# A change to a kernel

A Trainium2 kernel in Tile. Each change is traced through the code before it is run; then its result is given, and at the end why.

## The inputs

From the reference program:

~~~python
D_MODEL = 2048
BATCH = 1
SEQ = 512
DEPTH = 1
N_MIXERS = 2
GRID_W = 64
N_HEADS = 16
HEAD_DIM = D_MODEL // N_HEADS
WIN_H_MAX = 8
WIN_W = 16
CONV_WIDTH = 31
D_FF = 4 * D_MODEL
N_CONV_LAYERS = (DEPTH + N_MIXERS - 1) // N_MIXERS
N_NA_LAYERS = DEPTH // N_MIXERS
NORM_EPS = 1e-5
kernel_name = "hybrid_conformer_natten_encoder"
_drawn_inputs = setup_inputs
def setup_inputs(seed: int = 0) -> dict:
    key = jax.random.key(seed)
    ks = jax.random.split(key, 24)
    def nrm(k, shape, scale):
        return jax.random.normal(k, shape, jnp.float32) * scale
    d = D_MODEL
    return {
        "x": nrm(ks[0], (BATCH, SEQ, d), 1.0),
        "norm_mix_g": 1.0 + nrm(ks[1], (DEPTH, d), 0.02),
        "norm_ffn_g": 1.0 + nrm(ks[2], (DEPTH, d), 0.02),
        "final_norm_g": 1.0 + nrm(ks[3], (d,), 0.02),
        "conv_w_pw1": nrm(ks[4], (N_CONV_LAYERS, d, 2 * d), d ** -0.5),
        "conv_b_pw1": nrm(ks[5], (N_CONV_LAYERS, 2 * d), 0.02),
        "conv_w_dw": nrm(ks[6], (N_CONV_LAYERS, CONV_WIDTH, d), CONV_WIDTH ** -0.5),
        "conv_b_dw": nrm(ks[7], (N_CONV_LAYERS, d), 0.02),
        "conv_ln_g": 1.0 + nrm(ks[8], (N_CONV_LAYERS, d), 0.02),
        "conv_ln_b": nrm(ks[9], (N_CONV_LAYERS, d), 0.02),
        "conv_w_pw2": nrm(ks[10], (N_CONV_LAYERS, d, d), d ** -0.5),
        "conv_b_pw2": nrm(ks[11], (N_CONV_LAYERS, d), 0.02),
        "na_w_qkv": nrm(ks[12], (N_NA_LAYERS, d, 3 * d), d ** -0.5),
        "na_b_qkv": nrm(ks[13], (N_NA_LAYERS, 3 * d), 0.02),
        "na_rpb": nrm(ks[14], (N_NA_LAYERS, N_HEADS, 2 * WIN_H_MAX - 1, 2 * WIN_W - 1), 0.1),
        "na_w_o": nrm(ks[15], (N_NA_LAYERS, d, d), d ** -0.5),
        "na_b_o": nrm(ks[16], (N_NA_LAYERS, d), 0.02),
        "ffn_w_up": nrm(ks[17], (DEPTH, d, D_FF), d ** -0.5),
        "ffn_w_down": nrm(ks[18], (DEPTH, D_FF, d), D_FF ** -0.5),
    }
def setup_inputs(seed=0):
    import zlib
    import numpy as np
    out = dict(_drawn_inputs(seed))
    spreads = {}
    factors = {'norm_mix_g': 4.394,
     'norm_ffn_g': 3.32,
     'final_norm_g': 8.683,
     'conv_b_pw1': 4.394,
     'conv_ln_g': 4.199,
     'conv_ln_b': 4.88,
     'conv_b_pw2': 3.203,
     'conv_b_dw': 7.13}
    for name, (base, spread) in spreads.items():
        noise = np.random.default_rng([zlib.crc32(name.encode()), seed]).standard_normal(out[name].shape)
        drawn = base * np.exp(spread * noise) if base else spread * noise
        out[name] = __import__('jax').numpy.asarray(drawn.astype(out[name].dtype))
    for name, factor in factors.items():
        out[name] = (out[name] * factor).astype(out[name].dtype)
    return out
~~~

## The kernel

This version passes the check below.

~~~python
from contextlib import ExitStack
import concourse.bass as bass
import concourse.tile as tile
from concourse import mybir
from concourse.masks import make_identity
from concourse._compat import with_exitstack
F32 = mybir.dt.float32
F32R = mybir.dt.float32r
AF = mybir.ActivationFunctionType
ALU = mybir.AluOpType
PSUM = bass.MemoryType.PSUM
P = 128
T = 512
D = 2048
DFF = 8192
NK = D // P
CW = 31
HALF = CW // 2
UW = T + CW - 1
EPS = 1e-5
C_GMIX, C_GFFN, C_GFIN, C_BA, C_BG, C_BDW, C_LNG, C_LNB, C_BPW2 = (16 * i for i in range(9))
HT = T // 2
EDGE = HT + 16
POOL_TAPS = [5, 6] * 7 + [9]
LAST_POOL, LAST_PE = (8, 9), (7, 8)
PE_TAPS = max(LAST_PE)
PRE = 2
SQ_ENG = "AAPAAPAAPAAPAAPA"
SHIFT_FROM = 4
WARM = 12
X_AT = (1, 2, 4)
PE_AT = (2, 4)
SPLIT_AT = (1, 4)
TAIL = (20, 6, 4, 2, 3)
LN_AT = ((0, 2, 1), (0, 3, 0), (0, 3, 2))
FF_CHUNK = 1024
FIN_POOL = (3, 7)
@with_exitstack
def conformer_layer(ctx: ExitStack, tc: tile.TileContext, xT, vecs, wdw, w1, w2, wup, wdn, outT):
    nc = tc.nc
    const = ctx.enter_context(tc.tile_pool(name="const", bufs=1))
    acts = ctx.enter_context(tc.tile_pool(name="acts", bufs=1))
    wpool = ctx.enter_context(tc.tile_pool(name="wpool", bufs=4))
    pp = ctx.enter_context(tc.tile_pool(name="pp", bufs=1, space=PSUM))
    ctx.enter_context(tc.manual_schedule(engines={mybir.EngineType.PE}))
    vec = const.tile([P, 144], F32, name="vec")
    wd = const.tile([P, NK, CW], F32, name="wd")
    ones = const.tile([P, P], F32, name="ones")
    nc.vector.memset(ones, 1.0)
    ident = const.tile([P, P], F32, name="ident")
    make_identity(nc, ident)
    tiny = const.tile([P, 1], F32, name="tiny")
    nc.scalar.activation(out=tiny, in_=ones[:, 0:1], func=AF.Sigmoid)
    invd = const.tile([P, 2], F32, name="invd")
    nc.vector.memset(invd[:, 0:1], 1.0 / D)
    nc.vector.memset(invd[:, 1:2], -1.0 / D)
    nmean = const.tile([P, P], F32, name="nmean")
    nc.vector.memset(nmean, -1.0 / P)
    mhalf = const.tile([P, 4], F32, name="mhalf")
    nc.vector.memset(mhalf, -0.5)
    def col(base, k):
        return vec[:, base + k : base + k + 1]
    pieces = []
    w1v = w1.rearrange("(k p) (s c) -> p s k c", p=P, s=2)
    for j in range(NK):
        for k in range(0, NK, 4):
            pieces.append((w1v[:, :, k : k + 4, j * P : (j + 1) * P], [P, 2, 4, P]))
    n_p1 = len(pieces)
    def wide(w, r0, c0):
        pieces.append((w[r0 : r0 + 2 * P, c0 : c0 + 512].rearrange("(k p) c -> p k c", p=P), [P, 2, 512]))
    for g in range(4):
        for k in range(0, NK, 2):
            wide(w2, k * P, g * 512)
    for c in range(DFF // FF_CHUNK):
        for g in range(FF_CHUNK // 512):
            for k in range(0, NK, 2):
                wide(wup, k * P, c * FF_CHUNK + g * 512)
        for g in range(4):
            for k in range(0, FF_CHUNK // P, 2):
                wide(wdn, c * FF_CHUNK + k * P, g * 512)
    raws, prepped = {}, {}
    state = {"raw": 0, "prep": 0}
    def fetch(upto):
        while state["raw"] < min(upto, len(pieces)):
            i = state["raw"]
            src, shape = pieces[i]
            r = wpool.tile(shape, F32, tag="wr", name=f"wr{i}")
            if len(shape) == 4:
                for s in range(2):
                    nc.sync.dma_start(out=r[:, s], in_=src[:, s])
            else:
                nc.sync.dma_start(out=r, in_=src)
            raws[i] = r
            state["raw"] += 1
    def split_hi(i):
        shape = pieces[i][1]
        r = raws[i]
        pool, bufs = (ph1, 1) if i == n_p1 else (wpool, 4)
        hi = pool.tile(shape, F32R, tag="wh", name=f"wh{i}", bufs=bufs)
        lo = pool.tile(shape, F32R, tag="wl", name=f"wl{i}", bufs=bufs)
        prepped[i] = (hi, lo)
        nc.scalar.copy(out=hi, in_=r)
    def split_lo(i, eng):
        r = raws.pop(i)
        hi, lo = prepped[i]
        eng.tensor_tensor(out=lo, in0=r, in1=hi.bitcast(F32), op=ALU.subtract)
    def prep(upto):
        fetch(upto + 2)
        while state["prep"] < min(upto, len(pieces)):
            i = state["prep"]
            state["prep"] += 1
            if i:
                split_hi(i)
                split_lo(i, nc.gpsimd if 1 < i < n_p1 else nc.vector)
                continue
            shape = pieces[i][1]
            r = raws.pop(i)
            hi, lo = (wpool.tile(shape, F32R, tag=t, name=f"{t}{i}") for t in ("wh", "wl"))
            for h in range(2):
                nc.scalar.copy(out=hi[:, h], in_=r[:, h])
                nc.vector.tensor_tensor(out=lo[:, h], in0=r[:, h], in1=hi[:, h].bitcast(F32), op=ALU.subtract)
            prepped[i] = (hi, lo)
    def mm3(out, wh, wl, xh, xl, start, stop, **kw):
        nc.tensor.matmul(out, lhsT=wh, rhs=xh, start=start, stop=False, **kw)
        nc.tensor.matmul(out, lhsT=wh, rhs=xl, start=False, stop=False, **kw)
        nc.tensor.matmul(out, lhsT=wl, rhs=xh, start=False, stop=stop, **kw)
    banks_of = {"mm": 4, "x": 3, "y": 1}
    def bank(tag, name):
        return pp.tile([P, T], F32, tag=tag, name=name, bufs=banks_of[tag])
    def diag(r, name, pool):
        n = r.shape[1]
        dg = pool.tile([P, 4, P], F32, tag="diag", name=f"dg_{name}", bufs=2 if pool is ph1 else 1)[:, 0:n]
        nc.vector.tensor_tensor(
            out=dg,
            in0=ident[:, None, :].to_broadcast([P, n, P]),
            in1=r[:, :, None].to_broadcast([P, n, P]),
            op=ALU.mult,
        )
        return dg
    def spread(dg, out, start=True):
        nc.tensor.matmul(
            out, lhsT=ones, rhs=dg.rearrange("p a b -> p (a b)"), start=start, stop=True, skip_group_check=True
        )
        return out
    def colsum(b, c0, parts, t0, n, first, last, neg=0):
        for i, part in enumerate(parts):
            for t in range(n):
                nc.tensor.matmul(
                    b[:, c0 + t : c0 + t + 1],
                    lhsT=part[:, t0 + t * P : t0 + (t + 1) * P],
                    rhs=invd[:, neg : neg + 1],
                    start=first and i == 0 and t == 0,
                    stop=last and i == len(parts) - 1,
                    skip_group_check=True,
                )
    def rms_scale(b, name, pool, n=4):
        ms = pool.tile([P, n], F32, tag=f"ms{n}", name=f"ms_{name}", bufs=2)
        nc.vector.tensor_scalar_add(out=ms, in0=b[:, 0:n], scalar1=EPS)
        r = pool.tile([P, n], F32, tag=f"rr{n}", name=f"rr_{name}", bufs=2)
        nc.gpsimd.tensor_tensor(out=r, in0=ms, in1=mhalf[:, 0:n], op=ALU.pow)
        return diag(r, name, pool)
    p1 = ExitStack()
    ph1 = p1.enter_context(tc.tile_pool(name="ph1", bufs=2, reuse_waits="tile"))
    warm = bank("y", "warm")
    for _ in range(WARM):
        nc.tensor.matmul(warm[:, 0:P], lhsT=ones, rhs=ones, start=True, stop=True)
    xg = [ph1.tile([P, 4, T], F32, tag=f"v{g}", name=f"x{g}", bufs=1) for g in range(4)]
    def load_x(k, n):
        nc.sync.dma_start(
            out=xg[k // 4][:, k % 4 : k % 4 + n, :],
            in_=xT[k * P : (k + n) * P].rearrange("(k p) t -> p k t", p=P),
        )
    nc.scalar.dma_start(out=vec, in_=vecs)
    load_x(0, 1)
    fetch(1)
    load_x(1, 1)
    load_x(2, 2)
    load_x(4, 2)
    fetch(2)
    load_x(6, 2)
    load_x(8, 4)
    fetch(3)
    load_x(12, 4)
    fetch(4)
    nc.sync.dma_start(out=wd, in_=wdw)
    ubuf = [ph1.tile([P, UW], F32, tag=f"u{i}", name=f"u{i}", bufs=1) for i in range(3)]
    for u in ubuf:
        nc.gpsimd.memset(u[:, 0:HALF], 0.0)
        nc.gpsimd.memset(u[:, HALF + T : UW], 0.0)
    def x_of(k):
        return xg[k // 4][:, k % 4, :]
    def split_scaled(pool, tag, name, src, g):
        hi = pool.tile([P, T], F32R, tag=tag[0], name=f"{name}h", bufs=1)
        lo = pool.tile([P, T], F32R, tag=tag[1], name=f"{name}l", bufs=1)
        nc.scalar.activation(out=hi, in_=src, func=AF.Copy, scale=g)
        nc.vector.scalar_tensor_tensor(
            out=lo, in0=src, scalar=g, in1=hi.bitcast(F32), op0=ALU.mult, op1=ALU.subtract
        )
        return hi, lo
    ah, al = [None] * NK, [None] * NK
    ssp = bank("x", "ssx")
    ss = ph1.tile([P, T], F32, tag="S", name="ss", bufs=1)
    for k in range(NK):
        if k % 4 == 2 or k == 0:
            prep(min((k + 2) // 4 + 1, 4))
        ah[k], al[k] = split_scaled(acts, (f"a{2 * k}", f"a{2 * k + 1}"), f"hx{k}", x_of(k), col(C_GMIX, k))
    for k in range(NK):
        sq = ph1.tile([P, T], F32, tag=("sq", "vt", "pc")[k % 3], name=f"sqx{k}")
        eng = SQ_ENG[k]
        if eng == "A":
            nc.scalar.activation(out=sq, in_=x_of(k), func=AF.Square)
        else:
            (nc.gpsimd if eng == "P" else nc.vector).tensor_mul(out=sq, in0=x_of(k), in1=x_of(k))
        if k == 0:
            nc.vector.tensor_copy(out=ssp, in_=sq)
        else:
            nc.vector.tensor_add(out=ss if k == NK - 1 else ssp, in0=sq, in1=ssp)
    def pw1(j, t0=0, n=T, more=False, hooks=None):
        pa, pg = bank("mm", f"pa{j}_{t0}")[:, 0:n], bank("mm", f"pg{j}_{t0}")[:, 0:n]
        for k in range(0, NK, 4):
            i = 4 * j + k // 4
            prep(min(i + 4, n_p1))
            wh, wl = prepped[i] if more else prepped.pop(i)
            for kk in range(4):
                if hooks and k + kk in hooks:
                    hooks[k + kk]()
                xh, xl = ah[k + kk][:, t0 : t0 + n], al[k + kk][:, t0 : t0 + n]
                for s, b in ((0, pa), (1, pg)):
                    mm3(b, wh[:, s, kk], wl[:, s, kk], xh, xl, k + kk == 0, k + kk == NK - 1)
        return pa, pg
    vg = [None] * 4
    box = {}
    def glu(j, pa, pg, t0=0):
        n = pa.shape[1]
        tg = ph1.tile([P, T], F32, tag="tg", name=f"tg{j}_{t0}", bufs=1)[:, 0:n]
        if j < PRE:
            nc.vector.tensor_mul(out=tg, in0=pg, in1=box["rmix"])
            pg = tg
        nc.scalar.activation(out=tg, in_=pg, func=AF.Sigmoid, bias=col(C_BG, j))
        if j < PRE:
            ta = ph1.tile([P, T], F32, tag="ta", name=f"ta{j}", bufs=1)
            nc.vector.tensor_mul(out=ta, in0=pa, in1=box["rmix"])
            pa = ta
        nc.vector.scalar_tensor_tensor(
            out=ubuf[j % 3][:, HALF + t0 : HALF + t0 + n],
            in0=pa,
            scalar=col(C_BA, j),
            in1=tg,
            op0=ALU.add,
            op1=ALU.mult,
        )
    def conv_parts(j, npool, t0=0, n=T, npe=0):
        u = ubuf[j % 3][:, t0 : t0 + n + CW - 1]
        vt = ph1.tile([P, T], F32, tag="vt", name=f"vt{j}_{t0}")[:, 0:n]
        if t0 == 0:
            box["chain"] = [bank("x", f"acc{j}_{i}") for i in range(2)]
        chain = [b[:, t0 : t0 + n] for b in box["chain"]]
        end = CW - npe
        pc = []
        def on_pool(c):
            pm = ph1.tile([P, T], F32, tag="pm", name=f"pm{j}_{t0}_{c}", bufs=3)[:, 0:n]
            if c == 0:
                nc.scalar.activation(
                    out=pm, in_=u[:, 0:n], func=AF.Identity, scale=wd[:, j, 0:1], bias=col(C_BDW, j)
                )
                pc.append(pm)
                return
            nc.scalar.activation(out=pm, in_=u[:, c : c + n], func=AF.Copy, scale=wd[:, j, c : c + 1])
            pn = ph1.tile([P, T], F32, tag="pc", name=f"pc{j}_{t0}_{c}")[:, 0:n]
            nc.gpsimd.tensor_add(out=pn, in0=pc[-1], in1=pm)
            pc.append(pn)
        def on_vector(c):
            acc = chain[(c - npool) % 2]
            src = acc
            if c == npool and j >= SHIFT_FROM:
                src = box["kb"][:, t0 : t0 + n]
            elif c < npool + 2:
                nc.vector.tensor_scalar_mul(out=acc, in0=u[:, c : c + n], scalar1=wd[:, j, c : c + 1])
                return
            nc.vector.scalar_tensor_tensor(
                out=acc if c < end - 1 else vt,
                in0=u[:, c : c + n],
                scalar=wd[:, j, c : c + 1],
                in1=src,
                op0=ALU.mult,
                op1=ALU.add,
            )
        def join():
            nc.vector.tensor_add(out=vt, in0=vt, in1=chain[(end - npool) % 2])
        return on_pool, on_vector, join, vt, pc
    def conv(j, npool):
        on_pool, on_vector, join, vt, pc = conv_parts(j, npool)
        for c in range(npool):
            on_pool(c)
        for c in range(npool, CW):
            on_vector(c)
        join()
        if j % 4 == 0:
            vg[j // 4] = ph1.tile([P, 4, T], F32, tag=f"v{j // 4}", name=f"v{j // 4}", bufs=1)
        nc.gpsimd.tensor_add(out=vg[j // 4][:, j % 4], in0=vt, in1=pc[-1])
    def conv_pe(acce, t0, n, i0, i1, npe):
        u = ubuf[(NK - 1) % 3]
        for i in range(i0, i1):
            c = CW - 1 - i
            nc.tensor.matmul(
                acce[:, t0 : t0 + n],
                lhsT=box["dgw"][:, i],
                rhs=u[:, t0 + c : t0 + c + n],
                start=i == 0,
                stop=i == npe - 1,
                skip_group_check=True,
            )
    def shift():
        box["kb"] = bank("y", "kb")
        nc.tensor.matmul(box["kb"], lhsT=nmean, rhs=vg[0][:, 0, :], start=True, stop=True)
    def sums(j):
        v = vg[j // 4][:, j % 4, :]
        if j < SHIFT_FROM:
            nc.vector.tensor_add(out=v, in0=v, in1=box["kb"])
        sq = ph1.tile([P, T], F32, tag="sq", name=f"sq{j}")
        nc.scalar.activation(out=sq, in_=v, func=AF.Square)
        box[j] = (v, sq)
        if j == NK - 2:
            return
        if j == 0:
            box["S"] = ph1.tile([P, T], F32, tag="S", name="S", bufs=1)
            box["Q"] = ph1.tile([P, T], F32, tag="Q", name="Q", bufs=1)
            nc.gpsimd.tensor_copy(out=box["S"], in_=v)
            nc.gpsimd.tensor_copy(out=box["Q"], in_=sq)
        else:
            nc.gpsimd.tensor_add(out=box["S"], in0=box["S"], in1=v)
            nc.gpsimd.tensor_add(out=box["Q"], in0=box["Q"], in1=sq)
    def x_sum():
        with tc.high_priority():
            b = bank("x", "cs_mix")
            colsum(b, 0, [ss], 0, 4, True, True)
            box["dg"] = rms_scale(b, "mix", ph1)
    def x_scale():
        with tc.high_priority():
            box["rbank"] = spread(box["dg"], bank("x", "sp_mix"))
            box["rmix"] = ph1.tile([P, T], F32, name="rmix", bufs=1)
            nc.scalar.copy(out=box["rmix"], in_=box["rbank"])
    for j in range(NK - 1):
        banks = pw1(j, hooks={X_AT[1]: x_sum, X_AT[2]: x_scale} if j == X_AT[0] else None)
        if j < PRE - 1:
            held = banks
            continue
        if j == PRE - 1:
            xn = ph1.tile([P, 3, T], F32, tag="xn", name="xn", bufs=1)
            for k in range(NK):
                t = xn[:, k % 3, :]
                if k % 2:
                    nc.gpsimd.tensor_mul(out=t, in0=x_of(k), in1=box["rmix"])
                else:
                    nc.vector.tensor_mul(out=t, in0=x_of(k), in1=box["rbank"])
                ah[k], al[k] = split_scaled(acts, (f"a{2 * k}", f"a{2 * k + 1}"), f"hn{k}", t, col(C_GMIX, k))
            if PRE == 2:
                glu(0, *held)
        glu(j, *banks)
        if j == 3:
            shift()
            for i in range(2):
                sums(i)
        if j >= 1:
            conv(j - 1, POOL_TAPS[j - 1])
            if j >= 3:
                sums(j - 1)
        if j == NK - 3:
            box["dgw"] = ph1.tile([P, PE_TAPS, P], F32, tag="xn", name="dgw", bufs=1)
            for i in range(PE_TAPS):
                c = CW - 1 - i
                nc.scalar.activation(out=box["dgw"][:, i], in_=ident, func=AF.Copy, scale=wd[:, NK - 1, c : c + 1])
    last = NK - 1
    halves = (slice(0, HT), slice(HT, T))
    banks_a = pw1(last, 0, EDGE, more=True)
    fetch(n_p1 + 5)
    state["prep"] = n_p1 + 5
    split_hi(n_p1)
    split_lo(n_p1, nc.vector)
    glu(last, *banks_a)
    conv(last - 1, POOL_TAPS[last - 1])
    sums(last - 1)
    banks_b = pw1(last, HT, HT)
    S, Q = box["S"], box["Q"]
    ordered = {mybir.EngineType.DVE, mybir.EngineType.Activation, mybir.EngineType.Pool}
    sqlast = ph1.tile([P, T], F32, tag="sq", name="sqlast")
    vlast = vg[last // 4][:, last % 4]
    mus = ph1.tile([P, T], F32, name="mus", bufs=1)
    sh = [acts.tile([P, T], F32R, tag=f"a{2 * k}", name=f"sh{k}") for k in range(NK)]
    sl = [acts.tile([P, T], F32R, tag=f"a{2 * k + 1}", name=f"sl{k}") for k in range(NK)]
    st = [{}, {}]
    def ln_sums(h):
        t0 = HT * h
        colsum(cols, 4 * h, [S, box[last - 1][0]], t0, 2, h == 0, False, 1)
        colsum(cols, 4 * h + 2, [Q, box[last - 1][1]], t0, 2, False, False)
    def ln_last(h):
        t0 = HT * h
        colsum(cols, 4 * h, [vlast], t0, 2, False, True, 1)
        colsum(cols, 4 * h + 2, [sqlast], t0, 2, False, True)
    def ln_square(h):
        nc.scalar.activation(out=sqlast[:, halves[h]], in_=vlast[:, halves[h]], func=AF.Square)
    def ln_diag_mean(h):
        st[h]["dm"] = diag(cols[:, 4 * h : 4 * h + 2], f"mu{h}", ph1)
    def ln_mean(h):
        b = rstd[:, 0:HT]
        spread(st[h]["dm"], b, h == 1)
        nc.scalar.copy(out=mus[:, halves[h]], in_=b)
    def ln_m2(h):
        st[h]["m2"] = ph1.tile([P, 2], F32, name=f"m2{h}", bufs=1)
        nc.scalar.activation(out=st[h]["m2"], in_=cols[:, 4 * h : 4 * h + 2], func=AF.Square)
    def ln_var(h):
        st[h]["var"] = ph1.tile([P, 2], F32, name=f"var{h}", bufs=1)
        nc.vector.tensor_sub(out=st[h]["var"], in0=cols[:, 4 * h + 2 : 4 * h + 4], in1=st[h]["m2"])
    def ln_guard(h):
        v = st[h]["var"]
        nc.vector.tensor_scalar(out=v, in0=v, scalar1=0.0, scalar2=EPS, op0=ALU.max, op1=ALU.add)
    def ln_power(h):
        st[h]["r"] = ph1.tile([P, 2], F32, name=f"lnr{h}", bufs=1)
        nc.gpsimd.tensor_tensor(out=st[h]["r"], in0=st[h]["var"], in1=mhalf[:, 0:2], op=ALU.pow)
    def ln_diag_scale(h):
        st[h]["dr"] = diag(st[h]["r"], f"lnr{h}", ph1)
    def ln_scale(h):
        spread(st[h]["dr"], scale_of[h], h == 1)
    tmp = {}
    def ln_a(k, h):
        t = ph1.tile([P, T], F32, tag=("pc", "tg")[k % 2], name=f"lt{k}_{h}", bufs=2 - k % 2)[:, 0:HT]
        nc.gpsimd.tensor_add(out=t, in0=vg[k // 4][:, k % 4, halves[h]], in1=mus[:, halves[h]])
        tmp["t", k, h] = t
    def ln_b(k, h):
        t = ph1.tile([P, T], F32, tag=("vt", "ta")[k % 2], name=f"lu{k}_{h}", bufs=2 - k % 2)[:, 0:HT]
        nc.vector.tensor_mul(out=t, in0=tmp["t", k, h], in1=scale_of[h])
        s = ph1.tile([P, HT], F32, tag="ls", name=f"ls{k}_{h}")
        nc.scalar.activation(out=s, in_=t, func=AF.Silu, scale=col(C_LNG, k), bias=col(C_LNB, k))
        nc.scalar.copy(out=sh[k][:, halves[h]], in_=s)
        tmp["s", k, h] = s
    def ln_c(k, h):
        nc.vector.tensor_sub(
            out=sl[k][:, halves[h]], in0=tmp["s", k, h], in1=sh[k][:, halves[h]].bitcast(F32)
        )
    def ln(k):
        t = ph1.tile([P, T], F32, tag="pc", name=f"lt{k}")
        nc.gpsimd.tensor_add(out=t, in0=vg[k // 4][:, k % 4], in1=mus)
        t2 = ph1.tile([P, T], F32, tag="vt", name=f"lu{k}")
        for h in range(2):
            nc.vector.tensor_mul(out=t2[:, halves[h]], in0=t[:, halves[h]], in1=scale_of[h])
        s = ph1.tile([P, T], F32, tag="pm", name=f"ls{k}", bufs=3)
        nc.scalar.activation(out=s, in_=t2, func=AF.Silu, scale=col(C_LNG, k), bias=col(C_LNB, k))
        nc.scalar.copy(out=sh[k], in_=s)
        nc.vector.tensor_sub(out=sl[k], in0=s, in1=sh[k].bitcast(F32))
    with tc.manual_schedule(engines=ordered):
        acc0, rstd = bank("mm", "acce0"), bank("x", "acce1")
        npool, npe = LAST_POOL[0], LAST_PE[0]
        on_pool, on_vector, join, vt, pc = conv_parts(last, npool, 0, HT, npe)
        npool1, npe1 = LAST_POOL[1], LAST_PE[1]
        on_pool1, on_vector1, join1, vt1, pc1 = conv_parts(last, npool1, HT, HT, npe1)
        taps = list(range(npool1, CW - npe1))
        def some(n):
            for _ in range(n):
                if taps:
                    on_vector1(taps.pop(0))
        for c in range(npool):
            on_pool(c)
            if c in SPLIT_AT:
                split_hi(n_p1 + 1 + SPLIT_AT.index(c))
        for c in range(npool, TAIL[0]):
            on_vector(c)
        conv_pe(acc0, 0, HT, 0, npe, npe)
        glu(last, *(b[:, EDGE - HT : HT] for b in banks_b), EDGE)
        some(1)
        cols = bank("y", "cols")
        scale_of = cols[:, HT:T], rstd[:, HT:T]
        ln_sums(0)
        conv_pe(rstd, HT, HT, 0, PE_AT[0], npe1)
        for c in range(TAIL[0], CW - npe - 2):
            on_vector(c)
        v = vlast[:, halves[0]]
        nc.vector.tensor_add(out=v, in0=pc[-1], in1=acc0[:, halves[0]])
        for c in range(CW - npe - 2, CW - npe):
            on_vector(c)
        join()
        nc.vector.tensor_add(out=v, in0=v, in1=vt)
        for c in range(5):
            on_pool1(c)
            if c == 2:
                split_hi(n_p1 + 3)
        ln_square(0)
        for c in range(5, TAIL[1]):
            on_pool1(c)
        some(TAIL[2])
        ln_last(0)
        conv_pe(rstd, HT, HT, PE_AT[0], PE_AT[1], npe1)
        ln_m2(0)
        ln_diag_mean(0)
        ln_var(0)
        ln_guard(0)
        ln_power(0)
        some(3)
        ln_mean(0)
        nc.scalar.activation(out=tiny, in_=ones[:, 0:1], func=AF.Silu)
        ln_sums(1)
        ln_diag_scale(0)
        ln_scale(0)
        conv_pe(rstd, HT, HT, PE_AT[1], npe1, npe1)
        ln_a(0, 0)
        ln_a(1, 0)
        for c in range(TAIL[1], npool1):
            on_pool1(c)
        some(TAIL[3])
        for k in range(0, 8, 2):
            if k < 6:
                ln_a(k + 2, 0)
                ln_a(k + 3, 0)
            ln_b(k, 0)
            ln_b(k + 1, 0)
            if k == 2:
                v = vlast[:, halves[1]]
                nc.vector.tensor_add(out=v, in0=pc1[-1], in1=rstd[:, halves[1]])
                some(99)
                ln_c(k, 0)
                join1()
                nc.vector.tensor_add(out=v, in0=v, in1=vt1)
                ln_square(1)
                ln_c(k + 1, 0)
            else:
                some(TAIL[4])
                ln_c(k, 0)
                ln_c(k + 1, 0)
            if k < 4:
                split_lo(n_p1 + 1 + k // 2, nc.vector)
        split_lo(n_p1 + 3, nc.gpsimd)
        split_hi(n_p1 + 4)
        split_lo(n_p1 + 4, nc.vector)
    def second_sums():
        ln_last(1)
        with tc.manual_schedule(engines=ordered):
            ln_m2(1)
            ln_diag_mean(1)
            ln_var(1)
            ln_guard(1)
            ln_power(1)
            ln_diag_scale(1)
    def second_mean():
        ln_mean(1)
    def second_scale():
        ln_scale(1)
        with tc.manual_schedule(engines=ordered):
            ln_a(0, 1)
            for k in range(8):
                if k < 7:
                    ln_a(k + 1, 1)
                ln_b(k, 1)
                if k:
                    ln_c(k - 1, 1)
            ln_c(7, 1)
        for k in range(8, NK):
            ln(k)
        p1.close()
    ng = {"n": 0}
    pi = {"i": n_p1}
    def group(nk, rows_hi, rows_lo, hooks=None, split=0):
        n = ng["n"]
        ng["n"] += 1
        banks = box["banks"] = [bank("mm" if n % 2 == 0 else "xxxy"[m], f"g{n}_{m}") for m in range(4)]
        i0 = pi["i"]
        pi["i"] += nk // 2
        spans = [(h * HT, HT, p) for h in range(2) for p in range(split)]
        spans += [(0, T, p) for p in range(split, nk // 2)]
        for t0, w, p in spans:
            prep(i0 + p + 3 if t0 or w == T else min(i0 + p + 3, i0 + split))
            wh, wl = prepped[i0 + p]
            tok = slice(t0, t0 + w)
            order = [(kk, m) for kk in range(2) for m in range(4)]
            if w < T:
                order = [(kk, m) for m in range(4) for kk in range(2)]
            for kk, m in order:
                if hooks and kk == 0 and (t0, p, m) in hooks:
                    hooks[t0, p, m]()
                k = 2 * p + kk
                c = slice(m * P, (m + 1) * P)
                mm3(
                    banks[m][:, tok],
                    wh[:, kk, c],
                    wl[:, kk, c],
                    rows_hi[k][:, tok],
                    rows_lo[k][:, tok],
                    k == 0 and t0 == 0,
                    k == nk - 1,
                    skip_group_check=split > 0,
                )
        return banks
    hT = []
    gh, gl = [], []
    Q2 = None
    for g in range(4):
        hooks = {}
        if g == 0:
            hooks = dict(zip(LN_AT, (second_sums, second_mean, second_scale)))
        banks = group(NK, sh, sl, hooks, split=4 if g == 0 else 0)
        if g == 0:
            ph2 = ctx.enter_context(tc.tile_pool(name="ph2", bufs=2, reuse_waits="tile"))
            for i in range(4):
                t = ph2.tile([P, 4, T], F32, tag=f"h{i}", name=f"h{i}", bufs=1)
                nc.sync.dma_start(out=t, in_=xT[i * 4 * P : (i + 1) * 4 * P].rearrange("(k p) t -> p k t", p=P))
                hT.append(t)
            Q2 = ph2.tile([P, T], F32, tag="Q2", name="Q2", bufs=1)
        for m in range(4):
            k = 4 * g + m
            h = hT[g][:, m, :]
            nc.vector.scalar_tensor_tensor(
                out=h, in0=banks[m], scalar=col(C_BPW2, k), in1=h, op0=ALU.add, op1=ALU.add
            )
            if g < 3:
                hi, lo = split_scaled(ph2, (f"b{2 * k}", f"b{2 * k + 1}"), f"g{k}", h, col(C_GFFN, k))
            else:
                hi, lo = split_scaled(acts, (f"a{16 + 2 * m}", f"a{17 + 2 * m}"), f"g{k}", h, col(C_GFFN, k))
            gh.append(hi)
            gl.append(lo)
            sq = ph2.tile([P, T], F32, tag="sq", name=f"sqh{k}")
            nc.scalar.activation(out=sq, in_=h, func=AF.Square)
            if k == 0:
                nc.gpsimd.tensor_copy(out=Q2, in_=sq)
            else:
                nc.gpsimd.tensor_add(out=Q2, in0=Q2, in1=sq)
    r2 = const.tile([P, T], F32, name="r2")
    def ffn_sum():
        b = bank("x", "cs_ffn")
        colsum(b, 0, [Q2], 0, 4, True, True)
        box["dg"] = rms_scale(b, "ffn", ph2)
    def ffn_scale():
        nc.scalar.copy(out=r2, in_=spread(box["dg"], bank("x", "sp_ffn")))
    ffn_hooks = {(0, 3, 0): ffn_sum, (0, 4, 0): ffn_scale}
    n_chunks = DFF // FF_CHUNK
    kc = FF_CHUNK // P
    Q3 = ph2.tile([P, T], F32, tag="Q2", name="Q3", bufs=1)
    for c in range(n_chunks):
        zh, zl = [], []
        for g in range(kc // 4):
            banks = group(NK, gh, gl, ffn_hooks if c == 0 and g == 0 else None)
            for m in range(4):
                k = 4 * g + m
                t = acts.tile([P, T], F32, tag=f"a{24 + k % 3}", name=f"zt{c}_{k}")
                nc.vector.scalar_tensor_tensor(
                    out=t, in0=banks[m], scalar=0.0, in1=r2, op0=ALU.max, op1=ALU.mult
                )
                z = acts.tile([P, T], F32, tag=f"a{27 + k % 3}", name=f"z{c}_{k}")
                nc.scalar.activation(out=z, in_=t, func=AF.Square)
                hi = acts.tile([P, T], F32R, tag=f"a{2 * k}", name=f"zh{c}_{k}")
                lo = acts.tile([P, T], F32R, tag=f"a{2 * k + 1}", name=f"zl{c}_{k}")
                nc.scalar.copy(out=hi, in_=z)
                nc.vector.tensor_sub(out=lo, in0=z, in1=hi.bitcast(F32))
                zh.append(hi)
                zl.append(lo)
        for g in range(4):
            end = c == n_chunks - 1
            if end and g == 3:
                break
            banks = group(kc, zh, zl)
            for m in range(4):
                k = 4 * g + m
                h = hT[g][:, m, :]
                nc.vector.tensor_add(out=h, in0=h, in1=banks[m])
                if end:
                    sq = ph2.tile([P, T], F32, tag=f"b{k}", name=f"sqo{k}", bufs=1)
                    nc.scalar.activation(out=sq, in_=h, func=AF.Square)
                    nc.scalar.activation(out=h, in_=h, func=AF.Copy, scale=col(C_GFIN, k))
                    if k == 0:
                        nc.vector.tensor_copy(out=Q3, in_=sq)
                    else:
                        nc.vector.tensor_add(out=Q3, in0=Q3, in1=sq)
    sqs = [ph2.tile([P, T], F32, tag=f"b{12 + m}", name=f"sqo{12 + m}", bufs=1) for m in range(4)]
    def finish(t0):
        tok = slice(t0, t0 + HT)
        with tc.manual_schedule(engines=ordered):
            for m in range(4):
                h = hT[3][:, m, tok]
                nc.vector.tensor_add(out=h, in0=h, in1=box["banks"][m][:, tok])
                nc.scalar.activation(out=sqs[m][:, tok], in_=h, func=AF.Square)
                if t0 == 0 and m:
                    nc.vector.tensor_add(out=Q3[:, tok], in0=Q3[:, tok], in1=sqs[m - 1][:, tok])
            if t0 == 0:
                nc.vector.tensor_add(out=Q3[:, tok], in0=Q3[:, tok], in1=sqs[3][:, tok])
            for m in range(4):
                h = hT[3][:, m, tok]
                nc.scalar.activation(out=h, in_=h, func=AF.Copy, scale=col(C_GFIN, 12 + m))
    def fin_sum(t0=0):
        b = bank("mm", f"cs_fin{t0}")
        colsum(b, 0, [Q3] if t0 == 0 else [Q3] + sqs, t0, 2, True, True)
        with tc.manual_schedule(engines=ordered):
            box["dg"] = rms_scale(b, f"fin{t0}", ph2, 2)
    def fin_scale(t0=0):
        tok = slice(t0, t0 + HT)
        rf = spread(box["dg"], bank("mm", f"sp_fin{t0}")[:, 0:HT])
        rfs = ph2.tile([P, T], F32, tag="sq", name=f"rfs{t0}")[:, 0:HT]
        with tc.manual_schedule(engines=ordered):
            nc.scalar.copy(out=rfs, in_=rf)
            for i in range(8):
                h2 = hT[i // 2][:, i % 2 * 2 : i % 2 * 2 + 2, tok]
                if i in FIN_POOL:
                    nc.gpsimd.tensor_mul(out=h2, in0=h2, in1=rfs[:, None, :].to_broadcast([P, 2, HT]))
                else:
                    nc.vector.tensor_mul(out=h2, in0=h2, in1=rf[:, None, :].to_broadcast([P, 2, HT]))
        for i in range(8):
            nc.sync.dma_start(
                out=outT[2 * i * P : 2 * (i + 1) * P, tok].rearrange("(k p) t -> p k t", p=P),
                in_=hT[i // 2][:, i % 2 * 2 : i % 2 * 2 + 2, tok],
            )
    group(
        kc,
        zh,
        zl,
        {(HT, 0, 0): lambda: finish(0), (HT, 0, 3): fin_sum, (HT, 1, 2): fin_scale},
        split=kc // 2,
    )
    finish(HT)
    fin_sum(HT)
    fin_scale(HT)
def kernel(**inputs):
    import numpy as np
    import concourse.bacc as bacc
    from concourse.bass_utils import run_bass_kernel_spmd
    a = {k: np.asarray(v) for k, v in inputs.items()}
    def cols(v):
        return v.reshape(-1, P).T
    arrays = {
        "xT": np.ascontiguousarray(a["x"][0].T),
        "vecs": np.ascontiguousarray(
            np.concatenate(
                [
                    cols(a["norm_mix_g"][0]),
                    cols(a["norm_ffn_g"][0]),
                    cols(a["final_norm_g"]),
                    cols(a["conv_b_pw1"][0]),
                    cols(a["conv_b_dw"][0]),
                    cols(a["conv_ln_g"][0]),
                    cols(a["conv_ln_b"][0]),
                    cols(a["conv_b_pw2"][0]),
                ],
                axis=1,
            )
        ),
        "wdw": np.ascontiguousarray(a["conv_w_dw"][0].reshape(CW, NK, P).transpose(2, 1, 0)),
        "w1": np.ascontiguousarray(a["conv_w_pw1"][0]),
        "w2": np.ascontiguousarray(a["conv_w_pw2"][0]),
        "wup": np.ascontiguousarray(a["ffn_w_up"][0]),
        "wdn": np.ascontiguousarray(a["ffn_w_down"][0]),
    }
    nc = bacc.Bacc("TRN2", target_bir_lowering=False, num_devices=1)
    args = [
        nc.dram_tensor(n, v.shape, mybir.dt.from_np(v.dtype), kind="ExternalInput").ap() for n, v in arrays.items()
    ]
    out = nc.dram_tensor("outT", (D, T), F32, kind="ExternalOutput").ap()
    with tile.TileContext(nc, schedule_with_timeline_sim=True) as tc:
        conformer_layer(tc, *args, out)
    r = run_bass_kernel_spmd(nc, [arrays], core_ids=[0])
    return np.ascontiguousarray(r.results[0]["outT"].T)[None]
~~~

## The check

Each version is built for the chip and then run in the instruction-level simulator with its race detector on. The run must end, and the outputs must be finite and agree with the reference within bounds. A version can fail by a data race, a semaphore race, a deadlock, NaN or inf, wrong values, a read of memory that it has not written, or a refusal by the build. The simulator fills memory that was never written with NaN and refuses most reads of bytes that still belong to an earlier tile. Tile gives a tile its slot at its first write; tiles of one tag take their slots in the order in which the code first writes them, while other ready work may be reordered; a deadlock over slots is found when the kernel is built.

## Change 1, to the kernel above

~~~diff
--- before.py
+++ after.py
@@ -27,7 +27,8 @@
 PRE = 2
 SQ_ENG = "AAPAAPAAPAAPAAPA"
 SHIFT_FROM = 4
-WARM = 12
+WARM = 8
+SQ_LAG, ADD_FROM, FIRST_POOL = 2, 5, 6
 X_AT = (1, 2, 4)
 PE_AT = (2, 4)
 SPLIT_AT = (1, 4)
@@ -109,17 +110,8 @@
         while state["prep"] < min(upto, len(pieces)):
             i = state["prep"]
             state["prep"] += 1
-            if i:
-                split_hi(i)
-                split_lo(i, nc.gpsimd if 1 < i < n_p1 else nc.vector)
-                continue
-            shape = pieces[i][1]
-            r = raws.pop(i)
-            hi, lo = (wpool.tile(shape, F32R, tag=t, name=f"{t}{i}") for t in ("wh", "wl"))
-            for h in range(2):
-                nc.scalar.copy(out=hi[:, h], in_=r[:, h])
-                nc.vector.tensor_tensor(out=lo[:, h], in0=r[:, h], in1=hi[:, h].bitcast(F32), op=ALU.subtract)
-            prepped[i] = (hi, lo)
+            split_hi(i)
+            split_lo(i, nc.gpsimd if FIRST_POOL <= i < n_p1 else nc.vector)
     def mm3(out, wh, wl, xh, xl, start, stop, **kw):
         nc.tensor.matmul(out, lhsT=wh, rhs=xh, start=start, stop=False, **kw)
         nc.tensor.matmul(out, lhsT=wh, rhs=xl, start=False, stop=False, **kw)
@@ -165,23 +157,24 @@
     for _ in range(WARM):
         nc.tensor.matmul(warm[:, 0:P], lhsT=ones, rhs=ones, start=True, stop=True)
     xg = [ph1.tile([P, 4, T], F32, tag=f"v{g}", name=f"x{g}", bufs=1) for g in range(4)]
-    def load_x(k, n):
+    def load_x(k, n=1):
         nc.sync.dma_start(
             out=xg[k // 4][:, k % 4 : k % 4 + n, :],
             in_=xT[k * P : (k + n) * P].rearrange("(k p) t -> p k t", p=P),
         )
     nc.scalar.dma_start(out=vec, in_=vecs)
-    load_x(0, 1)
-    fetch(1)
-    load_x(1, 1)
-    load_x(2, 2)
-    load_x(4, 2)
-    fetch(2)
-    load_x(6, 2)
-    load_x(8, 4)
-    fetch(3)
-    load_x(12, 4)
-    fetch(4)
+    for i in range(4):
+        raws[i] = wpool.tile(pieces[i][1], F32, tag="wr", name=f"wr{i}")
+        prepped[i] = tuple(wpool.tile(pieces[i][1], F32R, tag=t, name=f"{t}{i}") for t in ("wh", "wl"))
+    state["raw"] = state["prep"] = 4
+    for k in range(NK):
+        if k == 0:
+            load_x(k)
+        nc.sync.dma_start(out=raws[k // 4][:, :, k % 4], in_=pieces[k // 4][0][:, :, k % 4])
+        if k and k < 4:
+            load_x(k)
+        elif k and k % 2 == 0:
+            load_x(k, 2)
     nc.sync.dma_start(out=wd, in_=wdw)
     ubuf = [ph1.tile([P, UW], F32, tag=f"u{i}", name=f"u{i}", bufs=1) for i in range(3)]
     for u in ubuf:
@@ -200,21 +193,43 @@
     ah, al = [None] * NK, [None] * NK
     ssp = bank("x", "ssx")
     ss = ph1.tile([P, T], F32, tag="S", name="ss", bufs=1)
-    for k in range(NK):
-        if k % 4 == 2 or k == 0:
-            prep(min((k + 2) // 4 + 1, 4))
-        ah[k], al[k] = split_scaled(acts, (f"a{2 * k}", f"a{2 * k + 1}"), f"hx{k}", x_of(k), col(C_GMIX, k))
-    for k in range(NK):
-        sq = ph1.tile([P, T], F32, tag=("sq", "vt", "pc")[k % 3], name=f"sqx{k}")
-        eng = SQ_ENG[k]
-        if eng == "A":
-            nc.scalar.activation(out=sq, in_=x_of(k), func=AF.Square)
+    sqx = {}
+    def square_x(k):
+        sqx[k] = ph1.tile([P, T], F32, tag=("sq", "vt", "pc")[k % 3], name=f"sqx{k}")
+        if SQ_ENG[k] == "A":
+            nc.scalar.activation(out=sqx[k], in_=x_of(k), func=AF.Square)
         else:
-            (nc.gpsimd if eng == "P" else nc.vector).tensor_mul(out=sq, in0=x_of(k), in1=x_of(k))
+            nc.gpsimd.tensor_mul(out=sqx[k], in0=x_of(k), in1=x_of(k))
+    def add_x(k):
         if k == 0:
-            nc.vector.tensor_copy(out=ssp, in_=sq)
+            nc.vector.tensor_copy(out=ssp, in_=sqx[k])
         else:
-            nc.vector.tensor_add(out=ss if k == NK - 1 else ssp, in0=sq, in1=ssp)
+            nc.vector.tensor_add(out=ss if k == NK - 1 else ssp, in0=sqx[k], in1=ssp)
+    ordered = {mybir.EngineType.DVE, mybir.EngineType.Activation, mybir.EngineType.Pool}
+    with tc.manual_schedule(engines=ordered):
+        added = 0
+        for k in range(NK):
+            ah[k], al[k] = split_scaled(acts, (f"a{2 * k}", f"a{2 * k + 1}"), f"hx{k}", x_of(k), col(C_GMIX, k))
+            i, kk = divmod(k, 4)
+            if i == 0 or kk % 2 == 0:
+                part = slice(kk, kk + 1 + (i > 0))
+                r, (hi, lo) = raws[i][:, :, part], prepped[i]
+                nc.scalar.copy(out=hi[:, :, part], in_=r)
+                nc.vector.tensor_tensor(
+                    out=lo[:, :, part], in0=r, in1=hi[:, :, part].bitcast(F32), op=ALU.subtract
+                )
+            if k >= SQ_LAG and len(sqx) < added + 6:
+                square_x(len(sqx))
+            if k >= ADD_FROM and (k - ADD_FROM) % 2 == 0:
+                add_x(added)
+                added += 1
+        while added < NK:
+            while len(sqx) < min(added + 6, NK):
+                square_x(len(sqx))
+            add_x(added)
+            added += 1
+    for i in range(4):
+        raws.pop(i)
     def pw1(j, t0=0, n=T, more=False, hooks=None):
         pa, pg = bank("mm", f"pa{j}_{t0}")[:, 0:n], bank("mm", f"pg{j}_{t0}")[:, 0:n]
         for k in range(0, NK, 4):
@@ -225,6 +240,13 @@
                 if hooks and k + kk in hooks:
                     hooks[k + kk]()
                 xh, xl = ah[k + kk][:, t0 : t0 + n], al[k + kk][:, t0 : t0 + n]
+                if j == 0:
+                    for w, x, stop in ((wh, xh, False), (wh, xl, False), (wl, xh, k + kk == NK - 1)):
+                        for s, b in ((0, pa), (1, pg)):
+                            nc.tensor.matmul(
+                                b, lhsT=w[:, s, kk], rhs=x, start=k + kk == 0 and x is xh and w is wh, stop=stop
+                            )
+                    continue
                 for s, b in ((0, pa), (1, pg)):
                     mm3(b, wh[:, s, kk], wl[:, s, kk], xh, xl, k + kk == 0, k + kk == NK - 1)
         return pa, pg
@@ -382,7 +404,6 @@
     sums(last - 1)
     banks_b = pw1(last, HT, HT)
     S, Q = box["S"], box["Q"]
-    ordered = {mybir.EngineType.DVE, mybir.EngineType.Activation, mybir.EngineType.Pool}
     sqlast = ph1.tile([P, T], F32, tag="sq", name="sqlast")
     vlast = vg[last // 4][:, last % 4]
     mus = ph1.tile([P, T], F32, name="mus", bufs=1)
~~~

### Trace

1. The diff, hunk by hunk.
 - Constants: `WARM` goes 12 to 8; `SQ_LAG, ADD_FROM, FIRST_POOL = 2, 5, 6` are new.
 - `prep`: the `i == 0` path goes, and lo halves of pieces 4 and 5 move to DVE. Tags `wr`, `wh`, `wl`.
 - Loads: `raws[0..3]` and `prepped[0..3]` are made up front, and weights and x arrive in 16 interleaved steps.
 - The split of x, split of pieces 0 to 3, squares and sum run in one manual block on DVE, Activation and Pool. Tags `sq`, `vt`, `pc`, `a0..a31`; the `x` bank `ssp`; `ss`.
 - `pw1`, j == 0: the matmul order changes over `pa`, `pg`.
 - `ordered` moves up.

2. Constants. `warm` in bank `y` receives 8 closed writes that nothing reads. The next `y` tile is `kb`, whose matmul has `start=True`. A shorter warm-up changes timing only.

3. Are all bytes of `raws[0..3]` and `xg` written? For k = 0..15 the DMA writes `raws[k // 4][:, :, k % 4]` from `pieces[k // 4][0][:, :, k % 4]`, shape [128, 2, 128] on both sides. Pieces are appended j first and then k in steps of 4, so pieces 0..3 are j = 0 with row blocks 0, 4, 8, 12. Weight block k therefore lands in piece k // 4, position k % 4.
 For x: k = 0 loads block 0 before the weight; k = 1, 2, 3 load one each; k = 4, 6, ..., 14 load two each. With starts of k % 4 = 0 or 2, no pair crosses a group. All 16 blocks are covered once.

4. Slots of `wr`, `wh`, `wl`. The pool has 4 buffers and four tiles of each tag are made. `state["raw"] = state["prep"] = 4` makes later `fetch` begin at wr4. In `pw1(0)`, i = 0, `prep(4)` calls `fetch(6)` and prepares nothing. At i = 1, `prep(5)` calls `fetch(7)` and `split_hi(4)`.
 wr4 needs wr0's slot, released after the ACT copies and DVE subtractions of piece 0. wh4 needs wh0's slot, released by the matmuls of blocks 0..3, which precede it on PE. Does any instruction in the manual block need a slot that PE frees? The first four tiles of each tag are the whole set of buffers, so none does, and the PE and ACT chains do not close on each other. `raws.pop(i)` for 0..3 only drops names; `split_lo` pops from piece 4 upward.

5. Are all parts of hi and lo written before matmuls read them? For i = 0 each kk runs with `part = slice(kk, kk + 1)`: 0, 1, 2, 3. For i > 0 only kk = 0 and 2 run, with width 2: {0, 1}, {2, 3}. At k = 4 the copy reads weight blocks 4 and 5, and block 5's DMA was traced earlier, so the read is ordered behind it. At k = 14 it reads blocks 14 and 15. Matmuls of `wh[:, s, kk]` come later in the code, so Tile orders them after these writes. Order among `sync` DMAs is not relied on: the Trainium skill's DMA page says completion is not FIFO per issuing engine, but each reader waits through Tile's dependency on the bytes it reads.

6. Are the new operands legal? `hi[:, :, part]` has free dims [2, 2, 128] with steps 512, 128, 1, or [2, 1, 128]. Three free dims fit the three 3-D patterns that the Trainium skill's scalar-operands page gives for the two-tensor form. Everything is SBUF and starts at partition 0, so the two SBUF inputs share a quadrant. The bitcast keeps 4 bytes. The F32R tiles are written by ACT and DVE in the same types as in `split_hi` and `split_lo`.

7. The square window, by hand. k = 2, 3, 4 issue squares 0, 1, 2. At k = 5 square 3 goes first, then `add_x(0)`; added = 1. k = 6 gives square 4; k = 7 square 5, then add 1. k = 8: 6 < 8, square 6. k = 9: square 7, add 2. k = 10: square 8. k = 11: 9 < 9 is false, then add 3. k = 12: square 9. k = 13: no square, add 4. k = 14: square 10. k = 15: no square, add 5.
 The tail starts with added = 6 and 11 squares; it issues square 11, add 6, and so on to add 15, which writes `ss`.

8. Can the fixed order deadlock over `sq`, `vt`, `pc`? Three tags of two slots hold six squares; square n reuses the slot of square n − 6. The guard `len(sqx) < added + 6` means n − 6 < added, so add n − 6 stands earlier on DVE. At k = 8, square 6 needs add 0, issued at k = 5. In the tail, square 11 needs add 5, issued at k = 15. Each add reads a square issued earlier on ACT or Pool, and each lo subtraction reads an earlier hi. Every edge inside the block points backward in code order, so no cycle exists.

9. Engines and tags of the squares: n % 3 == 2 are the 'P' letters (2, 5, 8, 11, 14), all in tag `pc`; the rest are ACT. No letter calls for DVE, so dropping that branch loses nothing. Pool reads x in SBUF and never touches PSUM. `ssp` is DVE only: `tensor_copy` at k = 0, then adds with one PSUM input each. `ss` is then read by `x_sum` on PE, which waits for the last add; that add depends on no j = 0 matmul.

10. `pw1(0)`: per block the order is wh·xh into pa and pg, wh·xl into pa and pg, then wl·xh into both. `start` is true only for block 0 with `w is wh and x is xh`; the tuple carries those same objects, so the identity test holds on exactly one matmul per bank. For wl·xh `x is xh` is true but `w is wh` is false. `stop` is true only on the third pair at block 15, once per bank. `pa` and `pg` are separate `mm` banks, so by the Trainium skill's PSUM page one's `first_mm` cannot clear the other's bits. No product is lost: 3 × 2 per block, as in `mm3`.
 `hooks` is None at j = 0, since hooks go to j = X_AT[0] = 1; the `continue` skips nothing else.

11. `FIRST_POOL`: pieces 4 and 5 have lo on DVE, which is legal as it was for other pieces. Might a Pool or DVE split that is hoisted block the manual stream? The splits of piece 4 on wait on j = 0 matmuls, which need block instructions, so a builder that placed them ahead on the same engine would stall; but they are not ready then, while the block's instructions are, and they come later in the code. How the builder ranks them is not printed. No printed line forces that order.

12. `ordered` is defined before its new first use and stays local to the function for the closures in the tail. SBUF tags and sizes are unchanged, so no new space total arises.

13. Weighing: coverage of weights and x, accumulation flags, and slot reuse all close. The riskiest new access is the fixed-order reuse of the six square slots, closed by `len(sqx) < added + 6`; next is the partial write of `wh`/`wl`, closed by the two-wide `part`. The remaining doubt is the builder's placing of unordered work beside the manual block. The forecast is that the version passes.

Verdict before the run: it passes the check (chance of passing: 88 in 100).

### Result

The version passed the check.

## Why change 1 passed

A near version deadlocked:

~~~text
DeadlockException: Deadlock detected!
Tile sqx11_256 (needed by I-257, InstTensorTensor from kernel.py::202) is waiting for a slot of tag 'pc' of pool 'ph1' (bufs=2); all of that tag's slots are held by sqx5_211, sqx8_235.
Tile sqx10_250 (needed by I-251, InstActivation from kernel.py::200) is waiting for a slot of tag 'vt' of pool 'ph1' (bufs=2); all of that tag's slots are held by sqx4_205, sqx7_226.
Tile wh7_419 (needed by I-421, InstTensorCopy from kernel.py::103) is waiting for a slot of tag 'wh' of pool 'wpool' (bufs=4); all of that tag's slots are held by wh3_114, wh4_324, wh5_355, wh6_386.
[cut]
~~~

From that version to this one:

~~~diff
--- before.py
+++ after.py
@@ -208,5 +208,5 @@
     ordered = {mybir.EngineType.DVE, mybir.EngineType.Activation, mybir.EngineType.Pool}
     with tc.manual_schedule(engines=ordered):
-        todo, added = list(range(NK)), 0
+        added = 0
         for k in range(NK):
             ah[k], al[k] = split_scaled(acts, (f"a{2 * k}", f"a{2 * k + 1}"), f"hx{k}", x_of(k), col(C_GMIX, k))
@@ -219,15 +219,12 @@
                     out=lo[:, :, part], in0=r, in1=hi[:, :, part].bitcast(F32), op=ALU.subtract
                 )
-            if k >= SQ_LAG:
-                square_x(k - SQ_LAG)
+            if k >= SQ_LAG and len(sqx) < added + 6:
+                square_x(len(sqx))
             if k >= ADD_FROM and (k - ADD_FROM) % 2 == 0:
                 add_x(added)
                 added += 1
-        for k in range(NK - SQ_LAG, NK):
-            while added < k - 3:
-                add_x(added)
-                added += 1
-            square_x(k)
         while added < NK:
+            while len(sqx) < min(added + 6, NK):
+                square_x(len(sqx))
             add_x(added)
             added += 1
~~~

The place most likely to break is slot reuse among the squares inside `with tc.manual_schedule(engines=ordered):`. Tags `sq`, `vt`, `pc` have two slots each, so square n reuses the slot of square n − 6 and needs `add_x(n - 6)` finished. With ACT and DVE held to code order, that add must not depend on ACT work behind the square.

The near version issued `square_x(k - SQ_LAG)` on every trip from k = `SQ_LAG` on, with no bound by `added`. At k = 12 it issued square 10 on ACT, whose `vt` slot needs add 4, but add 4 is issued only at k = 13, behind that trip's lo subtraction on DVE. That subtraction reads the hi written by ACT's `split_scaled` of k = 13, which stands behind square 10. The cycle closes. The message shows it: sqx10 waits for `vt`, held by sqx4 and sqx7; sqx11 waits for `pc`, held by sqx5 and sqx8. wh7 is likely a consequence: wh3's matmuls need the later x splits.

`len(sqx) < added + 6` delays square 10 to k = 14, after add 4 at k = 13. The tail's `min(added + 6, NK)` keeps the same bound. The rule, a slot is freed only when its tile's last use, here the add's read, has finished, fits the message and the tag counts in the code.

On a chip. No chip run of this version is shown, and a pass in the simulator leaves that open.

The trace in hindsight. The forecast was right. Step 8 decided it, with the window worked out in step 7: recounted, 9 squares stand after k = 10, none is added at k = 11, 13 or 15, square 10 falls at k = 14, and square 11 opens the tail after add 5. Step 11 left the builder's placing of unordered splits open; the pass settles that for this build. The near message, with wh4, wh5 and wh6 already holding slots, shows such splits starting while the block was still unfinished.

To carry over. When a fixed engine order is put over tiles that share few slots, find for each reuse the last use that frees the slot, and check that this use and everything queued ahead of it need nothing behind the waiting write.
